# A change to a kernel

A Trainium2 kernel in raw Bass. Each change is traced through the code before it is run; then its result is given, and at the end why.

## The inputs

From the reference program:

~~~python
D_MODEL = 2048
BATCH = 1
SEQ = 512
DEPTH = 1
CHUNK = 64
D_MIX = D_MODEL
ATTN_WIDTH = D_MIX // 2
SSD_WIDTH = D_MIX - ATTN_WIDTH
ATTN_HEAD_DIM = 128
ATTN_Q_HEADS = ATTN_WIDTH // ATTN_HEAD_DIM
ATTN_KV_HEADS = 2
ROPE_THETA = 500000.0
ROPE_PARTIAL_DIV = 4
IDX_HEADS = 16
IDX_HEAD_DIM = 64
IDX_TOPK_MAX = 256
Q_BLOCK = 128
SSD_HEAD_DIM = 64
SSD_HEADS = SSD_WIDTH // SSD_HEAD_DIM
SSD_GROUPS = 4
SSD_HEADS_PER_GROUP = SSD_HEADS // SSD_GROUPS
SSD_STATE = 128
SSD_CONV = 4
SSD_CHUNK = CHUNK
SSD_XBC_WIDTH = SSD_WIDTH + 2 * SSD_GROUPS * SSD_STATE
DEEPNORM_ALPHA = (2.0 * DEPTH) ** 0.25
DEEPNORM_BETA = (8.0 * DEPTH) ** -0.25
LN_EPS = 1e-5
RMS_EPS = 1e-5
IN_WIDTHS = (
    ATTN_Q_HEADS * ATTN_HEAD_DIM,
    ATTN_KV_HEADS * ATTN_HEAD_DIM,
    ATTN_KV_HEADS * ATTN_HEAD_DIM,
    ATTN_WIDTH,
    IDX_HEADS * IDX_HEAD_DIM,
    IDX_HEAD_DIM,
    IDX_HEADS,
    SSD_WIDTH,
    SSD_XBC_WIDTH,
    SSD_HEADS,
)
IN_TOTAL = sum(IN_WIDTHS)
VALUE_COL = 2
def setup_inputs(seed=0):
    out = dict(first_inputs(seed))
    for name, value in second_inputs(seed + 1).items():
        if name != "x":
            out[name + "_2"] = value
    return out
def setup_inputs(seed=0):
    import zlib
    import numpy as np
    out = dict(_drawn_inputs(seed))
    spreads = {}
    factors = {'conv_b': 7.585,
     'ln_b': 3.834,
     'norm1_g_2': 5.291,
     'gm_norm_g_2': 8.0,
     'gm_bs_2': 4.269,
     'q_norm_g_2': 8.0,
     'k_norm_g_2': 8.0,
     'out_norm_g_2': 6.091,
     'norm2_g_2': 4.954,
     'b_group_2': 8.0,
     'b_route_2': 8.0}
    for name, (base, spread) in spreads.items():
        noise = np.random.default_rng([zlib.crc32(name.encode()), seed]).standard_normal(out[name].shape)
        drawn = base * np.exp(spread * noise) if base else spread * noise
        out[name] = __import__('jax').numpy.asarray(drawn.astype(out[name].dtype))
    for name, factor in factors.items():
        out[name] = (out[name] * factor).astype(out[name].dtype)
    return out
~~~

## The kernel

This version passes the check below. Parts that the changes do not touch are left out, as marked.

~~~python
import concourse.bass as bass
from concourse import mybir
from contextlib import ExitStack
import numpy as np
F32 = mybir.dt.float32
I32 = mybir.dt.int32
ALU = mybir.AluOpType
ACT = mybir.ActivationFunctionType
AX = mybir.AxisListType
P = 128
S = 512
D = 2048
TT = S // P
KD = D // P
# ... lines 15 to 26 left out
ALPHA = 2.0 ** 0.25
# ... lines 28 to 30 left out
C_Q, C_K, C_ZA, C_QI, C_KI, C_Z, C_XBC, C_DT = 0, 1024, 1536, 2560, 3584, 3664, 4688, 6736
def host_constants():
# ... lines 33 to 64 left out
    at, cols, out = 0, {}, []
# ... lines 66 to 74 left out
        self.eng, self.own, self.n, self.last, self.counts = eng, own, 0, None, {}
    def do(self, ins, sem=None, value=None):
        if sem is None:
            self.n += 1
            ins.then_inc(self.own, 1)
            self.last = (self.own, self.n)
        else:
            if value is None:
                value = self.counts[sem.name] = self.counts.get(sem.name, 0) + 1
            ins.then_inc(sem, 1)
            self.last = (sem, value)
    def settle(self):
        self.eng.wait_ge(*self.last)
def program(nc, a, out):
    ctx = ExitStack()
    with ctx:
# ... lines 91 to 93 left out
        def sem(name):
            if name not in sems:
                sems[name] = ctx.enter_context(nc.semaphore(name))
            return sems[name]
        RX = sb("RX", [P, 8192])
        RH = sb("RH", [P, 8192])
        RM = sb("RM", [P, 8192])
        RW = sb("RW", [P, 8192])
        RA = sb("RA", [P, 10240])
# ... lines 103 to 107 left out
        X = RX[:, :].rearrange("p (k t) -> p k t", k=KD)
        H = RH[:, :].rearrange("p (t d) -> p t d", t=TT)
        Hx = RH[:, :].rearrange("p (t q k) -> p t k q", t=TT, k=KD)
        M = RM[:, :].rearrange("p (k t) -> p k t", k=KD)
# ... lines 112 to 116 left out
        bfm = RH[:, 4096:6144].rearrange("p (g t) -> p g t", g=SG)
        cfm = RH[:, 6144:8192].rearrange("p (g t) -> p g t", g=SG)
# ... lines 119 to 125 stand in the diff
        Dm = RA[:, 7168:8192].rearrange("p (s r l) -> p s r l", s=2, r=SR)
        Mt = [RA[:, b:b + 512].rearrange("p (r l) -> p r l", r=SR) for b in (8192, 8704, 9344)]
        sqj = RA[:, 9984:10240]
        Z = RM[:, 0:4096].rearrange("p (t e) -> p t e", t=TT)
# ... lines 130 to 140 left out
        RT = RA[:, 6656:7680].rearrange("p (s n) -> p s n", s=2)
# ... lines 142 to 187 left out
        SM = sb("SM", [P, TT, 96])
# ... lines 189 to 214 left out
        ccol = sb("ccol", [P, KD])
        csil = ccol
# ... lines 217 to 223 left out
        bst = SM[:, 0, :].rearrange("p (t c s) -> p t c s", t=TT, c=4)
# ... lines 225 to 231 left out
        L = RA[:, 6144:6288].rearrange("p (t e) -> p t e", t=TT)
        L2 = RA[:, 7200:7344].rearrange("p (t e) -> p t e", t=TT)
        r4 = RA[:, 7168:7184].rearrange("p (t g) -> p t g", g=4)
        oh = RA[:, 7184:7200].rearrange("p (t g) -> p t g", g=4)
        gm1 = sb("gm1", [P, TT])
# ... lines 237 to 242 left out
        e1v = sb("e1v", [P, TT])
        e2v = sb("e2v", [P, TT])
# ... lines 245 to 283 left out
        chunks = [("xbc", w_in, C_XBC + 512 * i, 512, 16, False) for i in range(4)]
# ... lines 285 to 289 left out
        chunks += [("za", w_in, C_ZA + 512 * i, 512, 16, False) for i in range(2)]
        chunks += [("out", w_out, 512 * i, 512, 16, True) for i in range(4)]
        chunks += [(k, w_in2, c, 512, 16, True) for k, c in (("q2", 1024), ("k2", 1536), ("v2", 2048), ("va", 512), ("ua", 0))]
        chunks += [("out2", w_out2, 512 * i, 512, 8, True) for i in range(4)]
# ... lines 294 to 300 stand in the diff
            return [(h, n) for h in range(kk // 8) for n in range(1 if kind == "small" else 2)]
        def releases(c):
            return [(1, 1), (0, 1), (0, 0), (1, 0)] if c in FAST else quarters(c)
        loads, load_of, release_of = [], {}, {}
        landed = [0, 0, 0, 0]
        slots_in_turn = [0, 1, 2, 3]
        for c, ch in enumerate(chunks):
            for q in quarters(c):
                s = slots_in_turn[len(loads)]
                landed[s] += 32 if ch[0] in ("small", "out2") else 16
                load_of[c, q] = (s, landed[s])
                loads.append((c, q))
            for q in releases(c):
# ... lines 314 to 319 stand in the diff
        def plan(key, b):
            use[key] = (b, times[b])
            times[b] += 1
# ... lines 323 to 326 left out
        def posts(c):
            kind = chunks[c][0]
            i = c - first[kind]
            if kind == "xbc":
                return [("T", c, j) for j in range(4)] if i < 3 else []
# ... lines 332 to 340 stand in the diff
        def at_step(t):
            return Z_AT + t // KD, t % KD
# ... lines 343 to 372 left out
        for kt in range(KD):
            plan_aux(("xT", kt))
        plan_aux("pack")
        def plan_inside(c):
            for kt in range(KD):
# ... lines 378 to 429 left out
                if t in TURN_AT:
                    plan(("PT", *TURN_AT[t]), 6)
                if t in LOGITS_AT:
                    for r in range(2):
# ... lines 434 to 441 stand in the diff
                if c > stage[0] and c != IX_AT and c - 1 not in POST_AT.values():
# ... lines 443 to 451 left out
            if n == 1:
                plan("LT", 7)
                for tt in range(TT):
                    for q in range(2):
                        plan(("hS", tt, q), 4 + (2 * tt + q) % 3)
                for x in range(2):
                    plan(("LTT", x), 4 + x)
# ... lines 459 to 464 stand in the diff
            b, n = use[key]
            eng.wait_ge(bank_full[b], n + 1)
            return ps[b]
        def freed(key):
            b, n = use[key]
            return bank_free[b], n + 1
        small_landed = sem("small_landed")
        x_landed = sem("x_landed")
        slot_free = sem("slot_free")
        w_landed = [sem(f"w_landed{i}") for i in range(4)]
# ... lines 475 to 481 stand in the diff
        STREAM = [e for e in range(NE) if not KEPT <= e < KEPT + TWINS]
# ... lines 483 to 492 left out
        OVER_PIECES = ((12, 13, 14, 15, 16, 17), (0, 1, 2, 3, 4, 5), (6, 7, 8, 9, 10, 11), (12, 13, 14, 15, 16, 17))
        OVER_FREED = (0, -1, 0, 1)
        OVER_READ = 20
        piece_landed = [sem(f"piece{s}") for s in range(14)] + w_landed
# ... lines 497 to 502 left out
        def _(sp):
# ... lines 504 to 540 left out
            for c, q in loads:
                kind, w, col, width, kk, _ = chunks[c]
                h, half = q
                s, _ = load_of[c, q]
# ... lines 545 to 553 left out
                elif kind == "out2":
                    for part in range(2):
                        at = 4 * (1 - part)
                        sp.dma_start(W[:, s, 4 * part:4 * part + 4, :], rows[:, at:at + 4, col + 256 * half:col + 256 * half + 256]).then_inc(w_landed[s], 16)
                else:
                    at = 8 * (1 - h) if kind == "out" else 8 * h
# ... lines 560 to 610 left out
            with sp.Fori(0, NOVER // 4) as i:
                with sp.If(i * 4 < over):
                    for w in range(4):
                        u = w % 2
                        e = sp.value_load(blki[0:1, bass.ds(i * 4 + w, 1)], min_val=0, max_val=NE - 1)
                        at = OVER_PIECES[w]
                        sp.wait_ge(sem("half_up"), i * 4 + (NST + OVER_FREED[w]))
                        sp.dma_start(pieces[at[GATE0]], wgv[0][e]).then_inc(piece_landed[at[GATE0]], 16)
                        sp.dma_start(pieces[at[UP0]], wuv[0][e]).then_inc(piece_landed[at[UP0]], 16)
                        sp.wait_ge(sem("up_done"), i * 4 + (NST + OVER_FREED[w]))
                        sp.dma_start(pieces[at[GATE1]], wgv[1][e]).then_inc(piece_landed[at[GATE1]], 16)
                        sp.dma_start(pieces[at[UP1]], wuv[1][e]).then_inc(piece_landed[at[UP1]], 16)
                        sp.wait_ge(sem("down_done"), i * 4 + (NST + OVER_FREED[w]))
                        sp.dma_start(pieces[at[DOWN0]], wdv[0][e]).then_inc(piece_landed[at[DOWN0]], 16)
                        sp.dma_start(pieces[at[DOWN1]], wdv[1][e]).then_inc(piece_landed[at[DOWN1]], 16)
        @block.gpsimd
        def _(pool):
            st = Steps(pool, sem("pool_done"))
            wm = a["w_mod_2"].rearrange("(p k) n -> p k n", k=KD)
            def heads(x):
# ... lines 631 to 640 stand in the diff
                if s in GROUP_AT:
                    for c in GROUP_AT[s]:
# ... lines 643 to 659 left out
            for h in range(2):
                part = slice(1024 * h, 1024 * h + 1024)
                pool.dma_start(WR[:, 8 * h:8 * h + 8, 0:4], a["w_group_2"][0, part].rearrange("(q j) n -> q j n", j=8)).then_inc(sem("router_landed"), 16)
                pool.dma_start(WR[:, 8 * h:8 * h + 8, 4:36], a["w_route_2"][0, part].rearrange("(q j) n -> q j n", j=8)).then_inc(sem("router_landed"), 16)
            xn2_rows = xn2_d.rearrange("t (h d) -> (t h) d", h=2)
            out_rows = out[0].rearrange("t (h d) -> (t h) d", h=2)
            def gather(w, index):
                pool.indirect_dma_start(out=xg[w], out_offset=None, in_=xn2_rows, in_offset=bass.IndirectOffsetOnAxis(ap=index, axis=0),
                                        bounds_check=2 * S - 1, oob_is_err=False).then_inc(sem(f"xg_landed{w}"), 16)
# ... lines 669 to 710 left out
        def _(pe):
            def claim(key):
                b, n = use[key]
                if n:
                    pe.wait_ge(bank_free[b], n)
                return ps[b]
            def full(ins, key):
                ins.then_inc(bank_full[use[key][0]], 1)
                last[0] = (bank_full[use[key][0]], use[key][1] + 1)
            last = [None]
# ... lines 721 to 805 left out
            def beside(c, kt):
# ... lines 807 to 865 left out
            def project(c):
                kind, w, col, width, kk, token_major = chunks[c]
                act = {"out": M, "out2": yT}.get(kind, X)
                banks = []
                for kt in range(kk):
# ... lines 871 to 873 left out
                        pe.wait_ge(sem("attended"), 8)
                    if c == first["out2"]:
                        pe.wait_ge(*freed(("yT", kt)))
                    if k == 0:
                        for q in quarters(c):
                            if q[0] == h:
                                s, count = load_of[c, q]
                                pe.wait_ge(w_landed[s], count)
                    if c == 0:
                        pe.wait_ge(*freed(("xT", kt)))
                    for j in range(4):
# ... lines 885 to 887 left out
                        if kind == "small":
                            ins = nc.tensor.matmul(banks[j][:, 0:width], act[:, ka, j * P:(j + 1) * P], quarter(c, (h, 0))[:, k, 0:width],
                                                   start=kt == 0, stop=kt == kk - 1)
                            if k == 7 and j == 3 and kt < kk - 1:
                                ins.then_inc(slot_free, 1)
                        elif token_major:
                            for n in range(2):
                                ins = nc.tensor.matmul(banks[j][:, 256 * n:256 * n + 256], act[:, ka, j * P:(j + 1) * P], quarter(c, (h, n))[:, k, :],
                                                       start=kt == 0 and n == 0, stop=kt == kk - 1, skip_group_check=True)
                                if k == 7 and j == 3 and (n == 0 or kt < kk - 1):
                                    ins.then_inc(slot_free, 1)
                        else:
                            ins = nc.tensor.matmul(banks[j][:, :], quarter(c, (h, j // 2))[:, k, (j % 2) * P:(j % 2 + 1) * P], act[:, kt, :],
                                                   start=kt == 0, stop=kt == kk - 1)
                            if k == 7 and j % 2 and kt < kk - 1:
                                ins.then_inc(slot_free, 1)
                        if kt == kk - 1:
                            full(ins, key)
                            if j == 3:
                                pe.wait_ge(*last[0])
                                pe.sem_inc(slot_free, 1 if token_major else 2)
# ... lines 909 to 914 stand in the diff
                for j in range(4):
                    bk = claim(("P", c, j))
# ... lines 917 to 919 left out
                    for kt in range(kk):
                        ka = (kt + 8) % KD if c == LAST_OUT else kt
                        h, k = divmod(kt, 8)
                        for n in range(2):
                            if j == 0 and k == 0:
                                s, count = load_of[c, (h, n)]
                                pe.wait_ge(w_landed[s], count)
                            ins = nc.tensor.matmul(bk[:, 256 * n:256 * n + 256], act[:, ka, j * P:(j + 1) * P], quarter(c, (h, n))[:, k, :],
                                                   start=kt == 0 and n == 0, stop=kt == kk - 1, skip_group_check=True)
                            if j == 3 and k == 7 and (n == 0 or kt < kk - 1):
                                ins.then_inc(slot_free, 1)
                    full(ins, ("P", c, j))
                    if j == 3:
                        pe.wait_ge(*last[0])
                        pe.sem_inc(slot_free, 1)
# ... lines 935 to 954 left out
            def route_rows(tt):
# ... lines 956 to 958 left out
                for j in range(8):
                    lo = 64 * (j % 2)
                    ins = nc.tensor.matmul(bk[lo:lo + 36, tt * P:(tt + 1) * P], WR[:, 8 + j, :], XS[tt % 2][:, j, :], start=False, stop=tt == 3 and j >= 6,
                                           skip_group_check=True)
# ... lines 963 to 977 left out
            def post(c):
                kind = chunks[c][0]
                i = c - first[kind]
                for key in posts(c):
# ... lines 982 to 989 left out
                    else:
                        pe.wait_ge(sem("rope_ready"), c - first["qi"] + 1)
# ... lines 992 to 1006 left out
            def stage(n):
                for c in STAGES[n]:
                    if c == LAST_OUT:
                        project_tiles(c, {2: (0,), 3: (1, 2)})
                    elif c == LAST2:
                        project_tiles(c, {})
                    elif c == FIRST_IN:
# ... lines 1014 to 1019 stand in the diff
                        pe.wait_ge(small_landed, 16 * N_SMALL)
# ... lines 1021 to 1047 left out
            nc.tensor.matmul(bk[:, 0:P], C["before"], EM.rearrange("p t e -> p (t e)"), start=True, stop=False, skip_group_check=True)
# ... lines 1049 to 1116 left out
            with pe.Fori(0, NOVER // 4) as i:
                with pe.If(i * 4 < over):
                    for w in range(4):
                        u = w % 2
                        at = OVER_PIECES[w]
# ... lines 1122 to 1138 left out
        def _(act):
            st = Steps(act, sem("act_done"))
            def fn(dst, src, func, s=None, v=None, **kw):
                st.do(nc.scalar.activation(dst, src, func, **kw), s, v)
            for tt in range(TT):
                act.dma_start(H[:, tt, :], a["x"][0, tt * P:(tt + 1) * P, :]).then_inc(x_landed, 16)
# ... lines 1145 to 1152 stand in the diff
                for key in posts(c):
                    j = key[2]
                    bk = filled(act, key)
                    if kind == "xbc":
                        src = bk[:, :].rearrange("p (t e) -> p t e", t=TT)
                        dst = xs[:, :, (4 * i + j) * P:(4 * i + j + 1) * P] if i < 2 else btm[:, :, j * P:(j + 1) * P]
# ... lines 1159 to 1167 left out
            def work(c):
                kind = chunks[c][0]
                i = c - first[kind]
                for j in range(4):
                    key = ("P", c, j)
                    if kind == "xbc":
                        if j == 0 and c > 0:
                            take_post(c - 1)
# ... lines 1176 to 1181 stand in the diff
                        fn(SM[:, j, :], filled(act, key)[:, 0:96], ACT.Copy, *freed(key))
                    elif kind in ("q", "kv", "qi"):
                        bk = filled(act, key)
                        if kind == "kv":
                            fn(V[:, j, :], bk[:, 256:512], ACT.Copy)
                        fn(T[:, j, :], bk[:, :], ACT.Copy, *freed(key))
                    elif kind == "za":
                        if i:
                            act.wait_ge(sem("attended"), j + 1)
                        fn(ZA[j], filled(act, key)[:, :], ACT.Silu, *freed(key))
                    elif kind in ("va", "ua"):
                        fn((VA if kind == "va" else UA)[:, j, :], filled(act, key)[:, :], ACT.Gelu, *freed(key))
                    elif kind in ("q2", "k2"):
                        fn(T2[:, j, :], filled(act, key)[:, :], ACT.Copy, *freed(key))
                        if j == 3:
                            for tt in range(TT):
                                act.wait_ge(*freed(("P", c, tt)))
                                fn(SQ[:, tt, :], T2[:, tt, :], ACT.Square)
                    elif kind == "out2":
                        if i == 2 and j == 0:
                            for k in range(1, 8, 2):
                                fn(XP[:, k, :], filled(act, ("hR", k))[:, :], ACT.Copy, *freed(("hR", k)))
                        square_part(i, j)
                    elif kind == "v2":
                        fn(V2[:, j, :], filled(act, key)[:, :], ACT.Copy, *freed(key))
                if kind in ("small", "q", "kv", "qi", "va", "q2", "k2", "ua"):
                    st.settle()
                    act.sem_inc(sem("copied"), 1)
                if kind in ("q2", "k2"):
                    act.wait_ge(sem("mean_ready"), ("q2", "k2").index(kind) + 1)
                    fn(rs[:, 0:16], rs[:, 0:16], ACT.Sqrt, sem("root_ready"))
# ... lines 1213 to 1364 left out
            def stage(n):
                for c in STAGES[n]:
# ... lines 1367 to 1384 left out
                    if c == SB_AT + 1:
# ... lines 1386 to 1392 left out
                        take_head(3)
# ... lines 1394 to 1403 stand in the diff
                        if (c, kt) in FRONT_AT:
# ... lines 1405 to 1428 left out
                    if c == IX_AT:
                        st.settle()
                        act.sem_inc(sem("index_turned"), 1)
# ... lines 1432 to 1441 left out
            act.wait_ge(sem("attended"), 8)
# ... lines 1443 to 1449 left out
            def square_row(tt):
# ... lines 1451 to 1454 left out
                fn(XR[tt], H[:, tt, :], ACT.Square, sem("squares_done"), accum_out=ss[:, tt:tt + 1])
            def normal_row(tt):
# ... lines 1457 to 1459 left out
                fn(XR[tt], H[:, tt, :], ACT.Copy, sem("xn_tile"), scale=ss[:, 8 + tt:9 + tt])
# ... lines 1461 to 1476 left out
            take_hidden(2)
# ... lines 1478 to 1487 stand in the diff
                nc.scalar.activation(SGt[u], ps[3][:, 0:256].rearrange("p (m x s) -> p m x s", m=2, x=2)[:, :, 0, :], ACT.Silu).then_inc(sem("silu_gate"), 1)
# ... lines 1489 to 1508 left out
            act.sem_inc(sem("scattered"), 1)
            act.wait_ge(sem("out_stored"), 16 * TT)
        @block.vector
        def _(dve):
            v = nc.vector
            st = Steps(dve, sem("dve_done"))
            def tt_(dst, x, y, op, s=None, n=None):
                st.do(v.tensor_tensor(dst, x, y, op), s, n)
# ... lines 1517 to 1521 left out
            def stt(dst, x, sc, y, op0, op1, s=None, n=None):
                st.do(v.scalar_tensor_tensor(out=dst, in0=x, scalar=sc, in1=y, op0=op0, op1=op1), s, n)
            def per(x, shape):
                return x.unsqueeze(len(x.shape)).to_broadcast(shape)
            mod_step = [0]
            def mod_steps(n):
                for _ in range(n):
                    s = mod_step[0]
                    vec, kt = divmod(s, KD)
                    dve.wait_ge(mod_landed[s % 2], 16 * (s // 2 + 1))
                    if kt == 0:
                        if s:
                            filled(dve, ("mod", vec - 1))
                        ts(macc, mring[:, s % 2, :], csil[:, kt:kt + 1], None, ALU.mult, s=mod_used)
                    else:
                        st.settle()
                        stt(macc, mring[:, s % 2, :], csil[:, kt:kt + 1], macc, ALU.mult, ALU.add, s=mod_used)
                    mod_step[0] += 1
                    if kt == KD - 1:
                        st.settle()
                        dve.sem_inc(mod_ready, 1)
# ... lines 1543 to 1610 left out
            def shift_row(tt):
# ... lines 1612 to 1617 left out
                stt(mv[:, tt, 0:1], mv[:, tt, 0:1], -1.0, rs[:, tt:tt + 1], ALU.mult, ALU.mult, s=sem("shift_ready"))
# ... lines 1619 to 1627 left out
            def take_hidden(tt):
                for q in (0, 1):
                    key = ("hT", tt, q)
                    bk = filled(dve, key)
                    for k in range(4):
# ... lines 1633 to 1638 stand in the diff
                    part = H[:, tt, 1536:2048]
                    stt(part, part, ALPHA, filled(dve, key)[:, :], ALU.mult, ALU.add, *freed(key))
                    dve.wait_ge(*st.last)
                    st.do(v.bn_stats(bst[:, tt, 3, :], part))
# ... lines 1643 to 1657 left out
                take_hidden(3)
                bk = filled(dve, "wsT")
# ... lines 1660 to 1671 stand in the diff
                    n = heads * 2 * half
                    A = RT[:, 0, 0:n].rearrange("p (h d) -> p h d", h=heads)
# ... lines 1674 to 1682 left out
            def inv_mean(dst, src, n, eps, s):
                ts(dst, src, 1.0 / n, eps, ALU.mult, ALU.add)
                st.settle()
                st.do(v.reciprocal(dst, dst), s)
            def work(c):
                kind = chunks[c][0]
# ... lines 1689 to 1697 stand in the diff
                        y = CV[:, j % 2, :]
                        ts(y, bk[:, :], pack[:, 48 + e:49 + e], pack[:, 64 + e:65 + e], ALU.mult, ALU.add)
# ... lines 1700 to 1703 left out
                        dve.sem_inc(sem("conv_done"), 1)
                elif kind == "small":
# ... lines 1706 to 1712 left out
                    dve.sem_inc(sem("ki_ready"), 1)
                elif kind in ("q", "kv", "qi"):
                    dve.wait_ge(sem("copied"), c - first["qi"] + 2)
# ... lines 1716 to 1721 left out
                    dve.sem_inc(sem("rope_ready"), 1)
                elif kind == "out":
                    if i == 0:
                        dve.wait_ge(x_landed, 32 * TT)
                    for tt in range(TT):
                        key = ("P", c, tt)
                        part = H[:, tt, i * 512:(i + 1) * 512]
# ... lines 1729 to 1751 left out
            def add_part(c, tt):
# ... lines 1753 to 1756 left out
                part = H[:, tt, cols]
# ... lines 1758 to 1878 left out
                    tt_(M[:, 4 * g + j, :], M[:, 4 * g + j, :], ZA[j], ALU.mult, sem("attended"))
# ... lines 1880 to 1903 left out
            def softplus(h):
# ... lines 1905 to 1907 left out
                for j in range(4):
                    part = tri(SPall, j)[:, 0:P]
# ... lines 1910 to 1940 left out
            def gate_spatial():
# ... lines 1942 to 1962 left out
                dve.sem_inc(sem("spatial_ready"), 1)
            def stage(n):
                for c in STAGES[n]:
# ... lines 1966 to 1978 left out
                    if c == SB_AT + 1:
# ... lines 1980 to 1984 left out
                        take_values(3)
                        scale_head(3)
                        gate_spatial()
                        continue
                    for kt in range(KD):
                        if (c, kt) in MODSUM_AT:
                            mod_take(MODSUM_AT[c, kt])
                        if 0 <= c - ZA_AT < 2:
# ... lines 1993 to 1999 stand in the diff
                    for kt in range(KD):
                        if (c, kt) in FRONT_AT:
# ... lines 2002 to 2009 left out
                            if i < SSD_MODSTEPS:
                                mod_steps(1)
# ... lines 2012 to 2017 stand in the diff
                        index_sums()
                    if c == LAST_OUT:
                        out_last(c)
                    elif c == LAST2:
# ... lines 2022 to 2037 left out
            st.settle()
            gl = L[:, :, 0:4]
# ... lines 2040 to 2046 stand in the diff
                tt_(onehot, onehot, rank, ALU.mult)
                st.settle()
                st.do(v.tensor_reduce(scratch_max, onehot, AX.X, ALU.max))
                st.settle()
# ... lines 2051 to 2057 stand in the diff
            for g in range(NG):
                tt_(el3[:, :, g, :], L[:, :, 4 + 8 * g:12 + 8 * g], oh[:, :, g:g + 1].to_broadcast([P, TT, 8]), ALU.mult)
# ... lines 2060 to 2066 left out
            stt(el[:, :, :], o1[:, :, :], OUT_OF_REACH, el[:, :, :], ALU.mult, ALU.add)
            st.settle()
            st.do(v.tensor_reduce(e2v[:, :], el[:, :, :], AX.X, ALU.max))
# ... lines 2070 to 2076 stand in the diff
            st.settle()
            tt_(EM[:, :, :], E1[:, :, :], E2[:, :, :], ALU.add, sem("choice_ready"))
# ... lines 2079 to 2090 left out
            tt_(spots, rank_[:, :].unsqueeze(2).unsqueeze(2).to_broadcast([P, 8, 2, BLK]), spot_no, ALU.is_equal, sem("first_onehots"))
# ... lines 2092 to 2148 left out
            def take_turned(w, taken):
                for n in range(2):
                    part = slice(4 * n, 4 * n + 4)
                    ins = v.tensor_tensor(xmul[:, part], ps[n][:, :].rearrange("p (j h s) -> p j h s", j=4, h=2),
# ... lines 2153 to 2155 left out
                v.tensor_tensor(xgT[w], xmul, per(by_chunk(MV[:, 3, :]), [P, 8, 2, BLK]), ALU.add).then_inc(sem("xt_ready"), 1)
# ... lines 2157 to 2159 left out
            def take_y(u, weight):
                for n in range(2):
                    part = slice(n * 512, (n + 1) * 512)
                    ins = v.scalar_tensor_tensor(out=yb[u][:, part], in0=ps[4 + n][:, :], scalar=weight, in1=gate2[:, part], op0=ALU.mult, op1=ALU.mult)
# ... lines 2164 to 2171 left out
            stt(blk[:, :], full64[:, :], 1.0, blk[:, :], ALU.min, ALU.mult)
            st.settle()
            tt_(blk[:, :], blk[:, :], dot[:, 0], ALU.add)
# ... lines 2175 to 2181 stand in the diff
            st.do(v.reciprocal(wa, wa))
# ... lines 2183 to 2191 left out
            dve.sem_inc(sem("onehots_ready"), 1)
# ... lines 2193 to 2198 left out
            dve.sem_inc(sem("order_known"), 1)
# ... lines 2200 to 2266 left out
~~~

## The check

Each version is built for the chip and then run in the instruction-level simulator with its race detector on. The run must end, and the outputs must be finite and agree with the reference within bounds. A version can fail by a data race, a semaphore race, a deadlock, NaN or inf, wrong values, a read of memory that it has not written, or a refusal by the build. The simulator fills memory that was never written with NaN and refuses most reads of bytes that still belong to an earlier tile.

## Change 1, to the kernel above

~~~diff
--- before.py
+++ after.py
@@ -119,7 +119,10 @@
         btm = RA[:, 0:2048].rearrange("p (t e) -> p t e", t=TT)
         SL = RA[:, 2048:4096].rearrange("p (s t) -> p s t", s=4)
         CV = RA[:, 4096:5120].rearrange("p (s t) -> p s t", s=2)
-        RAW = RA[:, 5120:7168].rearrange("p (s t) -> p s t", s=4)
+        RAWS = [RA[:, b:b + 2048].rearrange("p (s t) -> p s t", s=4) for b in (5120, 7168)]
+        sums_x = [RM[:, 2048 * n:2048 * n + 2048].rearrange("p (k t) -> p k t", k=8) for n in range(4)]
+        sums_out = [RX[:, 2048 * n:2048 * n + 2048].rearrange("p (k t) -> p k t", k=8) for n in range(4)]
+        out_parts = [RA[:, 4096 + 512 * n:4608 + 512 * n].rearrange("p (t e) -> p t e", t=2) for n in range(3)]
         xdt = RA[:, 2048:4096].rearrange("p (s e) -> p s e", s=2)
         xdd = RA[:, 4096:6144].rearrange("p (s e) -> p s e", s=2)
         Hst = RA[:, 6144:7168]
@@ -294,7 +297,7 @@
         first = {}
         for n, ch in enumerate(chunks):
             first.setdefault(ch[0], n)
-        FAST_X, FAST_OUT = [], []
+        FAST_X, FAST_OUT = [1, 2, 3], [first["out"] + 1, first["out"] + 2]
         FAST = FAST_X + FAST_OUT
         def quarters(c):
             kind, kk = chunks[c][0], chunks[c][4]
@@ -314,6 +317,15 @@
                 release_of[c, q] = len(slots_in_turn) - 3
                 slots_in_turn.append(load_of[c, q][0])
         last_release = [max(release_of[x] for x in loads if load_of[x][0] == s) for s in range(4)]
+        SEVEN = (("M1", "A11", (0, 0), 0), ("M5", "S1", (0, 1), 1), ("M2", "A12", (1, 0), 0), ("M3", "S4", (1, 1), 1),
+                 ("M6", "S2", (0, 1), 2), ("M7", "S3", (0, 0), 3), ("M4", "A22", (1, 0), 0))
+        def left(c, name):
+            act, sums = (M, sums_out) if c in FAST_OUT else (X, sums_x)
+            if name[0] == "S":
+                return sums[int(name[1]) - 1]
+            tokens, h = int(name[1]) - 1, int(name[2]) - 1
+            at = 8 * (1 - h) if c in FAST_OUT else 8 * h
+            return act[:, at:at + 8, 256 * tokens:256 * tokens + 256]
         def quarter(c, q):
             return W[:, load_of[c, q][0], :, :]
         use, times = {}, [0] * 8
@@ -332,9 +344,10 @@
             if kind in ("q", "qi", "q2", "k2"):
                 return [("T", c, j) for j in range(4)]
             return []
-        MODSUM_AT = {(2, 10): 0, (5, 2): 1, (9, 4): 2, (13, 4): 3, (15, 4): 4}
+        MODSUM_AT = {(3, 6): 0, (8, 4): 1, (10, 4): 2, (13, 4): 3, (15, 4): 4}
         MODSUM = {18: 5}
-        MODSTEPS = {0: 8, 1: 8, 2: 8, 3: 8, 8: 8, 11: 8, 14: 10, 15: 8, 16: 8}
+        MODSTEPS = {1: 4, 2: 6, 3: 4, 8: 4, 9: 12, 11: 8, 14: 10}
+        EARLY_MODSTEPS, GATED_MODSTEPS = 6, 4
         SSD_MODSTEPS = 8
         Z_AT = first["z"]
         SSD_FIRST = 8
@@ -434,8 +447,12 @@
                         plan(("S", LOGITS_AT[t], r), 4 + r)
         for n, stage in enumerate(STAGES):
             for c in stage:
-                for j in range(4):
-                    plan(("P", c, j), j)
+                if c in FAST:
+                    for name, _, _, b in SEVEN:
+                        plan(("P", c, name), (b + 2 * (FAST.index(c) % 2)) % 4)
+                else:
+                    for j in range(4):
+                        plan(("P", c, j), j)
                 plan_inside(c)
                 if c in MODSUM:
                     plan_aux(("mod", MODSUM[c]))
@@ -459,6 +476,9 @@
                 plan("rank", 6)
                 plan("slots0", 5)
                 plan("slots", 6)
+        LEFT_ORDER = ("S1", "S2", "S4", "S3")
+        def left_sums(c, name):
+            return 4 * (c in FAST_OUT) + LEFT_ORDER.index(name) + 1
         bank_full = [sem(f"bank_full{i}") for i in range(8)]
         bank_free = [sem(f"bank_free{i}") for i in range(8)]
         def filled(eng, key):
@@ -475,7 +495,6 @@
         mod_landed = [sem("mod_landed0"), sem("mod_landed1")]
         mod_used = sem("mod_used")
         mod_ready = sem("mod_ready")
-        xT_dve, xT_act = sem("xT_dve"), sem("xT_act")
         SMALL = []
         N_SMALL = 23
         LAST_OUT, FIRST_IN = first["out"] + 3, first["q2"]
@@ -631,10 +650,11 @@
                 return x.rearrange("p (h e) -> p h e", e=64)
             def per_head(x):
                 return x.unsqueeze(2).to_broadcast([P, 16, 64])
-            GROUP_AT = {34: (0, 1), 37: (2,), 41: (3,)}
+            before_z = EARLY_MODSTEPS + sum(MODSTEPS.get(c, 0) for c in range(Z_AT))
+            GROUP_AT = {before_z + 2: (0, 1), before_z + 5: (2,), before_z + 9: (3,)}
             for s in range(6 * KD):
                 v, kt = divmod(s, KD)
-                if s == 34:
+                if s == before_z + 2:
                     pool.wait_ge(small_landed, 16 * N_SMALL)
                     pool.wait_ge(sem("dtA_ready"), 1)
                     pool.wait_ge(sem("cum_exp"), 1)
@@ -909,6 +929,35 @@
                     if c == 0 and kt + 4 < kk:
                         turn_x(kt + 4)
                     beside(c, kt)
+            def project_seven(c):
+                token_major = chunks[c][5]
+                kt = 0
+                for n, (name, factor, q, _) in enumerate(SEVEN):
+                    a = left(c, factor)
+                    b = quarter(c, q)
+                    bk = claim(("P", c, name))
+                    if factor[0] == "S":
+                        pe.wait_ge(sem("left_sums"), left_sums(c, factor))
+                    if name in ("M1", "M2", "M3"):
+                        s, count = load_of[c, q]
+                        pe.wait_ge(w_landed[s], count)
+                    elif name in ("M5", "M6", "M7"):
+                        pe.wait_ge(sem("right_sums"), 3 * FAST.index(c) + ("M5", "M6", "M7").index(name) + 1)
+                    for k in range(8):
+                        for j in range(2):
+                            part, tile = slice(256 * j, 256 * j + 256), slice(j * P, j * P + P)
+                            x, y = (a[:, k, tile], b[:, k, :]) if token_major else (b[:, k, tile], a[:, k, :])
+                            ins = nc.tensor.matmul(bk[:, part], x, y, start=name not in ("M2", "M3") and k + j == 0, stop=k == 7, skip_group_check=True)
+                            if k + j == 0 and name in ("M6", "M7", "M4"):
+                                ins.then_inc(slot_free, 1)
+                            if k == 7 and j == 1:
+                                full(ins, ("P", c, name))
+                                if name == "M4":
+                                    pe.wait_ge(*last[0])
+                                    pe.sem_inc(slot_free, 1)
+                            if (16 * n + 2 * k + j + 1) % 7 == 0:
+                                beside(c, kt)
+                                kt += 1
             def project_tiles(c, between):
                 act = {"out": M, "out2": yT}.get(chunks[c][0], X)
                 kk = chunks[c][4]
@@ -1014,6 +1063,8 @@
                         project_tiles(c, {0: (3,)})
                         pe.wait_ge(sem("late_landed"), 32)
                         transposes("wsT", [WS[:, g, :] for g in range(4)])
+                    elif c in FAST:
+                        project_seven(c)
                     else:
                         project(c)
                     if c == 0:
@@ -1145,8 +1196,16 @@
             for kt in range(1, KD, 2):
                 bk = filled(act, ("xT", kt))
                 fn(X[:, kt, :], bk[:, :], ACT.Copy, *freed(("xT", kt)))
-            act.wait_ge(small_landed, 16 * N_SMALL)
-            fn(csil[:, :], ccol[:, :], ACT.Silu, sem("csil_ready"))
+                if kt == 7:
+                    act.wait_ge(small_landed, 16 * N_SMALL)
+                    fn(csil[:, :], ccol[:, :], ACT.Silu, sem("csil_ready"))
+            def pair(bk):
+                return bk[:, :].rearrange("p (t n) -> p t n", t=2)
+            def copy_product(c, name, dst):
+                key = ("P", c, name)
+                fn(dst, pair(filled(act, key)), ACT.Copy, *freed(key))
+            def raw(c, tokens, columns):
+                return RAWS[c % 2][:, 2 * columns:2 * columns + 2, 256 * tokens:256 * tokens + 256]
             def take_post(c):
                 kind = chunks[c][0]
                 i = c - first[kind]
@@ -1176,6 +1235,10 @@
                         act.wait_ge(sem("conv_done"), 4 * i + j + 1)
                         dst = SL[:, j, :] if i < 2 else (bfm if i == 2 else cfm)[:, j, :]
                         fn(dst, CV[:, j % 2, :], ACT.Silu, sem("silu_done"))
+                        if c + 1 in FAST and j == 1:
+                            copy_product(c + 1, "M1", raw(c + 1, 0, 1))
+                        if c + 1 in FAST and j == 3:
+                            copy_product(c + 1, "M5", raw(c + 1, 1, 1))
                     elif kind == "z":
                         fn(Z[:, j, i * 512:(i + 1) * 512], filled(act, key)[:, :], ACT.Silu, *freed(key))
                     elif kind == "small":
@@ -1394,10 +1457,17 @@
                         work(c)
                         gated2()
                         continue
-                    if chunks[c][0] == "xbc":
+                    if chunks[c][0] == "xbc" and c in FAST:
+                        copy_product(c, "M2", raw(c, 0, 0))
+                    elif chunks[c][0] == "xbc":
                         for j in range(4):
                             key = ("P", c, j)
-                            fn(RAW[:, j, :], filled(act, key)[:, :], ACT.Copy, *freed(key))
+                            fn(RAWS[c % 2][:, j, :], filled(act, key)[:, :], ACT.Copy, *freed(key))
+                    if c in FAST_OUT:
+                        if FAST_OUT.index(c):
+                            act.wait_ge(*freed(("P", c - 1, "M4")))
+                        copy_product(c, "M1", out_parts[0])
+                        copy_product(c, "M5", out_parts[1])
                     if c == Z_AT:
                         ssd_first()
                     for kt in range(KD):
@@ -1478,10 +1548,10 @@
             normal_row(3)
             take_hidden(3)
             stage(1)
-            act.wait_ge(sem("group_in"), 1)
-            fn(r4[:, :, :], r4[:, :, :], ACT.Exp, sem("group_exp"))
-            act.wait_ge(sem("pair_in"), 1)
-            fn(e2v[:, :], e2v[:, :], ACT.Exp, sem("pair_exp"))
+            act.wait_ge(sem("gates_in"), 1)
+            fn(r4[:, :, :], r4[:, :, :], ACT.Exp, sem("gates_exp"))
+            act.wait_ge(sem("gates_in"), 2)
+            fn(e2v[:, :], e2v[:, :], ACT.Exp, sem("gates_exp"))
             def copy_gu(u):
                 nc.scalar.activation(GUs[u], ps[2][:, 0:256], ACT.Copy).then_inc(sem("gu_copied"), 1)
             def silu_gate(u):
@@ -1633,6 +1703,77 @@
                         kt = 4 * q + k
                         ts(X[:, kt, tt * P:(tt + 1) * P], bk[:, k * P:(k + 1) * P], G1[:, kt:kt + 1], MV[:, 0, kt:kt + 1], ALU.mult, ALU.add,
                            *(freed(key) if k == 3 else (None, None)))
+            def pair(bk):
+                return bk[:, :].rearrange("p (t n) -> p t n", t=2)
+            def product(c, name):
+                return pair(filled(dve, ("P", c, name)))
+            def sum_left(c):
+                A = {x: left(c, x) for x in ("A11", "A12", "A21", "A22", "S1", "S2", "S3", "S4")}
+                tt_(A["S1"], A["A21"], A["A22"], ALU.add, sem("left_sums"))
+                dve.wait_ge(*st.last)
+                tt_(A["S2"], A["S1"], A["A11"], ALU.subtract, sem("left_sums"))
+                dve.wait_ge(*st.last)
+                tt_(A["S4"], A["A12"], A["S2"], ALU.subtract, sem("left_sums"))
+                tt_(A["S3"], A["A11"], A["A21"], ALU.subtract, sem("left_sums"))
+            def first_sum(c):
+                for q in ((0, 0), (0, 1)):
+                    s, count = load_of[c, q]
+                    dve.wait_ge(w_landed[s], count)
+                tt_(quarter(c, (0, 1)), quarter(c, (0, 1)), quarter(c, (0, 0)), ALU.subtract, sem("right_sums"))
+            def other_sums(c):
+                s, count = load_of[c, (1, 1)]
+                dve.wait_ge(w_landed[s], count)
+                filled(dve, ("P", c, "M5"))
+                dve.wait_ge(sem("right_sums"), 3 * FAST.index(c) + 1)
+                b11, b12, b21, b22 = (quarter(c, q) for q in ((0, 0), (0, 1), (1, 0), (1, 1)))
+                tt_(b12, b22, b12, ALU.subtract, sem("right_sums"))
+                dve.wait_ge(*st.last)
+                tt_(b11, b12, b11, ALU.subtract)
+                filled(dve, ("P", c, "M2"))
+                tt_(b21, b21, b12, ALU.subtract)
+                st.settle()
+                dve.sem_inc(sem("right_sums"), 1)
+            def combine_first(c, d12):
+                dve.wait_ge(*freed(("P", c, "M1")))
+                tt_(d12, d12, product(c, "M6"), ALU.add, *freed(("P", c, "M6")))
+            def combine_raw(c):
+                d12, d21, d22 = (RAWS[c % 2][:, 2 * n:2 * n + 2, 256 * t:256 * t + 256] for t, n in ((0, 1), (1, 0), (1, 1)))
+                combine_first(c, d12)
+                mod_steps(1)
+                dve.wait_ge(*freed(("P", c, "M6")))
+                tt_(d21, d12, product(c, "M7"), ALU.add, *freed(("P", c, "M7")))
+                tt_(d12, d12, product(c, "M3"), ALU.add, *freed(("P", c, "M3")))
+                dve.wait_ge(*freed(("P", c, "M7")))
+                dve.wait_ge(*freed(("P", c, "M5")))
+                tt_(d22, d22, d21, ALU.add)
+                tt_(d21, d21, product(c, "M4"), ALU.add, *freed(("P", c, "M4")))
+            def combine_out(c):
+                i = c - first["out"]
+                def h(tokens, columns):
+                    at = 512 * i + 256 * columns
+                    return H[:, 2 * tokens:2 * tokens + 2, at:at + 256]
+                d12, d22, d21 = out_parts
+                stt(h(0, 0), h(0, 0), ALPHA, product(c, "M2"), ALU.mult, ALU.add, *freed(("P", c, "M2")))
+                combine_first(c, d12)
+                mod_steps(2)
+                dve.wait_ge(*freed(("P", c, "M6")))
+                stt(h(0, 1), h(0, 1), ALPHA, d12, ALU.mult, ALU.add)
+                tt_(d21, d12, product(c, "M7"), ALU.add, *freed(("P", c, "M7")))
+                st.settle()
+                tt_(h(0, 1), h(0, 1), product(c, "M3"), ALU.add, *freed(("P", c, "M3")))
+                dve.wait_ge(*freed(("P", c, "M7")))
+                dve.wait_ge(*freed(("P", c, "M5")))
+                tt_(d22, d22, d21, ALU.add)
+                stt(h(1, 0), h(1, 0), ALPHA, d21, ALU.mult, ALU.add)
+                st.settle()
+                stt(h(1, 1), h(1, 1), ALPHA, d22, ALU.mult, ALU.add)
+                tt_(h(1, 0), h(1, 0), product(c, "M4"), ALU.add, *freed(("P", c, "M4")))
+                dve.wait_ge(*freed(("P", c, "M2")))
+                dve.wait_ge(*freed(("P", c, "M3")))
+                dve.wait_ge(*freed(("P", c, "M4")))
+                st.settle()
+                for tt in range(TT):
+                    st.do(v.bn_stats(bst[:, tt, i, :], H[:, tt, i * 512:(i + 1) * 512]))
             def out_last(c):
                 def residual(tt):
                     key = ("P", c, tt)
@@ -1660,12 +1801,19 @@
                 tt_(WS[:, :, :], bk[:, :].rearrange("p (g t) -> p g t", g=4), C["upto"].unsqueeze(1).to_broadcast([P, 4, P]), ALU.mult, *freed("wsT"))
             for kt in range(0, KD, 2):
                 st.do(v.tensor_copy(X[:, kt, :], filled(dve, ("xT", kt))[:, :]), *freed(("xT", kt)))
+                if kt in (8, 10, 12):
+                    if kt == 8:
+                        dve.wait_ge(sem("csil_ready"), 1)
+                    mod_steps(1)
+            dve.wait_ge(*freed(("xT", KD - 2)))
+            dve.wait_ge(*freed(("xT", KD - 1)))
+            sum_left(1)
+            mod_steps(EARLY_MODSTEPS - 3)
             dve.wait_ge(sem("const_landed"), 16)
             dve.wait_ge(small_landed, 16 * N_SMALL)
             st.do(v.tensor_copy(pack[:, 0:102], filled(dve, "pack")[:, 0:102]), *freed("pack"))
             st.settle()
             ts(pack[:, 102:103], pack[:, 96:97], float(DH) ** -0.5, None, ALU.mult)
-            dve.wait_ge(sem("csil_ready"), 1)
             def rotate(view, cos, sin, heads, half):
                 for tt in range(TT):
                     x = view[:, tt]
@@ -1689,9 +1837,13 @@
                 i = c - first[kind]
                 if kind == "xbc":
                     for j in range(4):
-                        key = ("P", c, j)
-                        dve.wait_ge(*freed(key))
-                        bk = RAW[:, j, :]
+                        if c in FAST:
+                            for name in ("M2", "M3", "M4"):
+                                dve.wait_ge(*freed(("P", c, name)))
+                            st.settle()
+                        else:
+                            dve.wait_ge(*freed(("P", c, j)))
+                        bk = RAWS[c % 2][:, j, :]
                         e = 4 * i + j
                         if e >= 2:
                             dve.wait_ge(sem("silu_done"), e - 1)
@@ -1993,7 +2145,26 @@
                             attend(KD * (c - ZA_AT) + kt)
                     if c == ZA_AT + 1:
                         gate_heads(1)
+                    if chunks[c][0] == "xbc":
+                        if c in FAST:
+                            other_sums(c)
+                            mod_steps(MODSTEPS[c] - 1)
+                            combine_raw(c)
+                        if c + 1 in FAST:
+                            first_sum(c + 1)
+                        work(c)
+                        continue
+                    if c in FAST_OUT:
+                        first_sum(c)
+                        other_sums(c)
+                        mod_steps(6)
+                        combine_out(c)
+                        continue
                     mod_steps(MODSTEPS.get(c, 0))
+                    if c == first["out"]:
+                        filled(dve, ("P", c - 1, 3))
+                        dve.wait_ge(sem("attended"), 8)
+                        sum_left(c + 1)
                     if c == Z_AT:
                         take_sums()
                         dve.wait_ge(sem("cum_exp"), 1)
@@ -2012,6 +2183,7 @@
                     if c == Z_AT + 2:
                         back(15)
                         gate_rows()
+                        mod_steps(GATED_MODSTEPS)
                     if c in MODSUM:
                         mod_take(MODSUM[c])
                     if c == IX_AT:
@@ -2040,7 +2212,7 @@
             st.do(v.tensor_reduce(gm1[:, :], gl, AX.X, ALU.max))
             st.settle()
             tt_(r4[:, :, :], gl, per(gm1[:, :], [P, TT, 4]), ALU.subtract)
-            tt_(oh[:, :, :], gl, per(gm1[:, :], [P, TT, 4]), ALU.is_equal, sem("group_in"))
+            tt_(oh[:, :, :], gl, per(gm1[:, :], [P, TT, 4]), ALU.is_equal, sem("gates_in"))
             def first_of(onehot, scratch_max, width):
                 rank = C["rank4" if width == 4 else "rank8"].unsqueeze(1).to_broadcast([P, TT, width])
                 st.settle()
@@ -2051,7 +2223,7 @@
                 tt_(onehot, onehot, per(scratch_max, [P, TT, width]), ALU.is_equal)
                 st.settle()
             first_of(oh[:, :, :], tmx[:, :], 4)
-            dve.wait_ge(sem("group_exp"), 1)
+            dve.wait_ge(sem("gates_exp"), 1)
             st.do(v.tensor_reduce(pg[:, :], r4[:, :, :], AX.X, ALU.add))
             st.settle()
             st.do(v.reciprocal(pg[:, :], pg[:, :]))
@@ -2070,7 +2242,7 @@
             st.settle()
             tt_(o2[:, :, :], el[:, :, :], per(e2v[:, :], [P, TT, 8]), ALU.is_equal)
             first_of(o2[:, :, :], tmx[:, :], 8)
-            tt_(e2v[:, :], e2v[:, :], e1v[:, :], ALU.subtract, sem("pair_in"))
+            tt_(e2v[:, :], e2v[:, :], e1v[:, :], ALU.subtract, sem("gates_in"))
             for E, o in ((E1, o1), (E2, o2)):
                 for g in range(NG):
                     tt_(E[:, :, 8 * g:8 * g + 8], o[:, :, :], oh[:, :, g:g + 1].to_broadcast([P, TT, 8]), ALU.mult)
@@ -2175,7 +2347,7 @@
             st.settle()
             eq, dest = BVW[:, :, 1], BVW[:, :, 0]
             tt_(eq, per(blk[:, :], [P, 8, NCOL]), C["block_no"][:, 0:NCOL].unsqueeze(1).to_broadcast([P, 8, NCOL]), ALU.is_equal)
-            dve.wait_ge(sem("pair_exp"), 1)
+            dve.wait_ge(sem("gates_exp"), 2)
             wa, wb = wab[:, 0:TT], wab[:, TT:2 * TT]
             ts(wa, e2v[:, :], 1.0, None, ALU.add)
             st.settle()
~~~

### Trace

1. Inventory, in diff order.
 - RAW becomes `RAWS` at RA 5120 and 7168. `sums_x` covers all of RM, `sums_out` all of RX, and `out_parts` RA 4096:5632.
 - `FAST_X` = 1, 2, 3. `FAST_OUT` = first out + 1 and + 2.
 - `SEVEN` and `left` are added. The MODSUM_AT and MODSTEPS tables change.
 - Bank plans for fast chunks, `left_sums`, and the pool's GROUP_AT step numbers change.
 - PE gets `project_seven` (`right_sums`, `slot_free`).
 - ACT: `csil_ready` moves earlier; products M1, M5, M2 are copied; the exp semaphores merge into `gates_in` and `gates_exp`.
 - DVE: sums, combines and early mod steps are added; the stage loop gets new branches.

2. Is the algebra right? `first_sum` makes T1 = B12-B11 in (0,1). `other_sums` makes T2 = B22-T1 there, T3 = T2-B11 = B22-B12 in (0,0), and B21-T2 = -T4 in (1,0). S1 to S4 are the usual Winograd left sums. M2 accumulates on M1 (C11), and M3 on M5. d12 = M1+M6, d21 = d12+M7, d12 += M5+M3, d22 = M5+d21, d21 += -A22·T4. All four blocks are right. `raw(c, 0, 1)` is d12 and `raw(c, 1, 1)` is d22, matching `combine_raw`.

3. PSUM flags. `start` is true only at k+j == 0, and the second 256 columns then find clear bits and overwrite, as the Trainium skill's PSUM page states. M2 has start False on M1's bank and adds. Its claim waits for M1's release by the ACT copy, so the copy sees M1 alone. Closed by `pe.wait_ge(bank_free[b], n)`.

4. Weight slots. `releases` gives (1,1), (0,1), (0,0), (1,0). Increments ride on the first matmul of M6, M7, M4, then one after M4: four per chunk, as before. Could DVE still read (1,1) at M6? M6 waits `right_sums` 3i+2, posted by the instruction that reads b22. Could (0,1) be reloaded while b21 reads T2? M7 waits 3i+3, which follows `st.settle()`. TensorE matmuls complete in program order, per the TensorE page. These hold.

5. Mod step count. Old table: 32+8+8+10+8+8 = 74. New: early 6, chunks 1 to 3 give 14, then 4+12+8+10 = 34, out chunks 2×(6+2) = 16, gated 4; total 74. `before_z` = 6+14 = 20, so the pool's group steps are 22, 25, 29, the same offsets as 34, 37, 41 from 32.

6. Chunk numbers. There are four xbc, one small, two z, five of qi/q/kv by their widths, and two za, so out starts at 14. This agrees with MODSUM's 18 being `first["q2"]`. `FAST_OUT` is 15 and 16, with FAST indexes 3 and 4.

7. Run chunk 1. DVE in chunk 0 issues `first_sum(1)` and then `work(0)`. ACT's `work(0)` copies M1 at j = 1 and M5 at j = 3. PE gets M2 and M3, DVE's `other_sums(1)` sees M5 and M2 full, M6 and M7 find banks 2 and 3 freed by the chunk 0 copies, and M4 waits for M2's copy at the head of ACT's chunk 1. There is no cycle. In chunk 2, M1 and M5 take banks 2 and 3, freed by `combine_raw(1)`; `right_sums` 4 comes from `first_sum(2)`, issued in DVE's chunk 1.

8. Run chunk 3 with (3, 6): 0. `beside(c, kt)` fires when 16n+2k+j+1 is a multiple of 7, so kt 6 is position 49, the first matmul of M3. DVE's kt loop runs `mod_take(0)` before `other_sums(3)`. Can PE reach 49 without it? It needs `right_sums` 7, from `first_sum(3)`, already issued in DVE's chunk 2, plus ACT's copies from `work(2)`, whose convolutions DVE has also issued. It can. Vector 0's 16 steps (6+4+6) are complete by then.

9. Run chunk 15 with (15, 4): 4. The DVE stage does `for kt in range(KD): if (c, kt) in MODSUM_AT: mod_take(MODSUM_AT[c, kt])` first. Only after that loop comes `if c in FAST_OUT: first_sum(c)`. PE reaches `beside(15, 4)` at position 35, which lies in M2 (33 to 48). Before it comes M5 (17 to 32), guarded by `pe.wait_ge(sem("right_sums"), 3 * FAST.index(c) + ...)` = 10. The three xbc chunks posted 9. The tenth is `first_sum(15)`, behind `mod_take(4)` on the same queue.

10. Does anything break that circle? Chunk 14's added branch does only `sum_left(c + 1)`, with no `first_sum`. DVE finishes vector 4 in chunk 14 (80 steps, assuming the other 22 all precede), so PE cannot be shown to sum it earlier than its table entry. The bodies of `beside` and `mod_take` are left out; the shared table, and `filled(dve, ("mod", vec - 1))` in `mod_steps`, indicate that PE sums at the entry and DVE takes the filled bank there. On that reading PE waits for `right_sums` 10 and DVE for the mod bank, for ever. Chunk 3 escaped only because its `first_sum` was issued one chunk early.

11. `combine_out` hazards. `st.settle()` after M7 covers the earlier write of h(0,1), and the last settle precedes `bn_stats`. ACT's next copy into `out_parts` waits for M4 of chunk 15, the last DVE instruction of the combine before the statistics. No race appears.

12. Buffers. RAWS[1] overlaps `Dm` and `Mt`; ACT's `work(3)` waits `conv_done` 16 before `ssd_first()`. `sums_out` overwrites X only after `filled(dve, ("P", c - 1, 3))` of the last za chunk. Other aliases of RA 4096:5632 and RX are left out.

13. Gates. `gates_in` 2 is posted after DVE has waited `gates_exp` 1, so the two increments on each semaphore are ordered.

14. Weighing: arithmetic, banks and slots hold. The one fault found is the cross wait in chunk 15, which would stop every schedule. It rests on `mod_take` waiting for PE's sum at the same table entry. The forecast is a deadlock.

Verdict before the run: it deadlocks (chance of passing: 19 in 100).

### Result

The version failed with a data race.

~~~text
RaceCondition: Single-core race (core 0)
READ(RW) without proper synchronization with prior op WRITE(RW) which is DVE instruction #67, but this READ is only synchronized with DVE instructions through #66.
Prior Instruction I-10651 : DVE TensorTensor wait:S[right_sums]>=4 out=[dt.float32@RW_set+2048:[[8192, 128], [1, 2048]]] in=[dt.float32@RW_set+4096:[[8192, 128], [1, 2048]], dt.float32@RW_set+2048:[[8192, 128], [1, 2048]]] op=AluOpType.subtract  update:S[right_sums]++1
Current Instruction I-10653 : DVE TensorTensor wait:S[right_sums]>=4 out=[dt.float32@RW_set+6144:[[8192, 128], [1, 2048]]] in=[dt.float32@RW_set+2048:[[8192, 128], [1, 2048]], dt.float32@RW_set+6144:[[8192, 128], [1, 2048]]] op=AluOpType.subtract  update:S[dve_done]++1
~~~

## Trying a fix

The message says that DVE I-10653, `tt_(b11, b12, b11, ALU.subtract)`, reads b12 at RW+2048 before I-10651, DVE #67, is known to have written it. Its wait is `right_sums` >= 4. This is `other_sums(2)`. Each fast chunk raises the semaphore three times, but the third comes from `dve.sem_inc(sem("right_sums"), 1)`, which `Steps.counts` misses. After chunk 1 the count is 2 and the semaphore 3, so the write that raises it to 5 is recorded as 4. The added `dve.wait_ge(*st.last)` then passes early. `first_sum(2)` has the same slip: 3 for 4, and `work(1)` settles on it. Both posts need their true values, 3i+1 and 3i+2, the formula that the PE waits use. The patch also mends the circle of steps 9 and 10, likely hidden here: `first_sum(15)` stands behind `mod_take(4)`.

~~~diff
--- before.py
+++ after.py
@@ -1720,5 +1720,5 @@
                     s, count = load_of[c, q]
                     dve.wait_ge(w_landed[s], count)
-                tt_(quarter(c, (0, 1)), quarter(c, (0, 1)), quarter(c, (0, 0)), ALU.subtract, sem("right_sums"))
+                tt_(quarter(c, (0, 1)), quarter(c, (0, 1)), quarter(c, (0, 0)), ALU.subtract, sem("right_sums"), 3 * FAST.index(c) + 1)
             def other_sums(c):
                 s, count = load_of[c, (1, 1)]
@@ -1727,5 +1727,5 @@
                 dve.wait_ge(sem("right_sums"), 3 * FAST.index(c) + 1)
                 b11, b12, b21, b22 = (quarter(c, q) for q in ((0, 0), (0, 1), (1, 0), (1, 1)))
-                tt_(b12, b22, b12, ALU.subtract, sem("right_sums"))
+                tt_(b12, b22, b12, ALU.subtract, sem("right_sums"), 3 * FAST.index(c) + 2)
                 dve.wait_ge(*st.last)
                 tt_(b11, b12, b11, ALU.subtract)
@@ -2139,4 +2139,6 @@
                         gate_spatial()
                         continue
+                    if c in FAST_OUT:
+                        first_sum(c)
                     for kt in range(KD):
                         if (c, kt) in MODSUM_AT:
@@ -2156,5 +2158,4 @@
                         continue
                     if c in FAST_OUT:
-                        first_sum(c)
                         other_sums(c)
                         mod_steps(6)
~~~

The wait before b11 becomes `right_sums` >= 5 in chunk 2, reached only by the write of b12, and the settle in `work(1)` waits for 4. No increment is added. In chunk 15 `first_sum` needs only landed weights, so M5 can run before `mod_take(4)` waits. The likely remaining risk lies in left-out aliases of RA and RX, and in the output chunks, which the failed run may not have reached. Chance of passing: 69 in 100.

The patched version passed the check.

The pass confirms the true value in the wait before the b11 subtraction; the patched version was not run on a chip. The patch cures the fault. "Both posts need their true values" is too strong: `work(1)` also waits for `freed(("P", c, "M4"))`, posted by the last combine write. Moving `first_sum` guesses at the unprinted `mod_take` and `beside`, was not tested alone, and makes `mod_take(4)` wait for chunk 15's weights.

## Why change 1 failed

`Steps.do` numbers an increment from `self.counts`, which sees only increments made through `do`. A bare `sem_inc` on the same semaphore makes every later number too small, so a wait on `st.last` can pass before its own instruction has ended. Before the change both FAST lists were empty and `right_sums` did not exist, so no such number was taken.

The Trainium skill's VectorE page says that the DRAIN does not make a same-engine read-after-write safe. Its stale cases are a `[P,1]` operand and a tail read, however; this read starts at the first of 2048 elements. Harm on a chip is therefore unclear.

The trace in hindsight. Step 4's statements on the semaphore hold: `right_sums` does reach 3i+2 and 3i+3, and PE waits for those real values. The gap is that it looked only at PE's waits and slot reloads. No step worked out what `dve.wait_ge(*st.last)` waits for between the b12 and b11 subtractions.

Step 7 ran chunk 1 in detail, where both counts agree up to that wait. For chunk 2 it even named `right_sums` 4, without setting it beside `counts`.

The circle of steps 9 and 10 was not shown by any run: the failing run stopped at chunk 2. The printed order supports it, but the bodies of `mod_take` and `beside` are left out, so it stays likely. The patched version does not have it, since `first_sum(c)` now stands ahead of the `MODSUM_AT` loop. Step 14 called it "the one fault found" and forecast a deadlock. That forecast was false for this run: even if the circle is real, it lies in chunk 15, later than this race.

To carry over. When a helper predicts a semaphore's value from its own count, list every increment of that semaphore, bare `sem_inc` calls included, and compute the waited value for the second trip as well as the first.
